# A change to a kernel

A Trainium2 kernel in Tile for eight cores. Each change is traced through the code before it is run; then its result is given, and at the end why.

## The inputs

From the reference program:

~~~python
D_MODEL = 2048
BATCH = 1
SEQ = 256
DEPTH = 1
D_MIX = D_MODEL
D_CONV = D_MIX // 2
CONV_GROUPS = 16
CONV_WIDTH = 3
D_MLSTM = D_MIX - D_CONV
MLSTM_HEADS = 4
MLSTM_HEAD_DIM = D_MLSTM // MLSTM_HEADS
MLSTM_CHUNK = 64
N_KEYS = 128
N_EXPERTS = N_KEYS * N_KEYS
PEER_HEADS = 8
PEER_TOPK = 16
D_KEY = 256
PEER_BLOCK = 128
EPS = 1e-6
D_IN_PROJ = 3 * D_CONV + 4 * D_MLSTM + 2 * MLSTM_HEADS
kernel_name = "hymba_conv_mlstm_peer_layer"
_drawn_inputs = setup_float32
def setup_float32(seed: int = 0) -> dict:
    key = jax.random.key(0)
    ks = jax.random.split(key, 16)
    f32 = jnp.float32
    nrm = lambda k, shape, s: jax.random.normal(k, shape, f32) * s
    x = jax.random.normal(ks[0], (BATCH, SEQ, D_MODEL), f32)
    norm_mix_g = 1.0 + nrm(ks[1], (DEPTH, D_MODEL), 0.02)
    w_in = nrm(ks[2], (DEPTH, D_MODEL, D_IN_PROJ), D_MODEL ** -0.5)
    b_igate = nrm(ks[3], (DEPTH, MLSTM_HEADS), 0.1)
    b_fgate = jnp.linspace(3.0, 6.0, MLSTM_HEADS, dtype=f32)[None, :] + nrm(ks[4], (DEPTH, MLSTM_HEADS), 0.1)
    conv_w = nrm(ks[5], (DEPTH, CONV_WIDTH, D_CONV), CONV_WIDTH ** -0.5)
    mlstm_norm_g = 1.0 + nrm(ks[6], (DEPTH, D_MLSTM), 0.02)
    w_out = nrm(ks[7], (DEPTH, D_MIX, D_MODEL), D_MIX ** -0.5)
    norm_ffn_g = 1.0 + nrm(ks[8], (DEPTH, D_MODEL), 0.02)
    w_query = nrm(ks[9], (DEPTH, D_MODEL, PEER_HEADS * D_KEY), D_MODEL ** -0.5)
    sub_keys_1 = nrm(ks[10], (DEPTH, N_KEYS, D_KEY // 2), (D_KEY // 2) ** -0.5)
    sub_keys_2 = nrm(ks[11], (DEPTH, N_KEYS, D_KEY // 2), (D_KEY // 2) ** -0.5)
    expert_u = nrm(ks[12], (DEPTH, N_EXPERTS, D_MODEL), D_MODEL ** -0.5)
    expert_v = nrm(ks[13], (DEPTH, N_EXPERTS, D_MODEL), PEER_HEADS ** -0.5)
    norm_final_g = 1.0 + nrm(ks[14], (D_MODEL,), 0.02)
    return {"x": x, "norm_mix_g": norm_mix_g, "w_in": w_in, "b_igate": b_igate,
            "b_fgate": b_fgate, "conv_w": conv_w, "mlstm_norm_g": mlstm_norm_g,
            "w_out": w_out, "norm_ffn_g": norm_ffn_g, "w_query": w_query,
            "sub_keys_1": sub_keys_1, "sub_keys_2": sub_keys_2, "expert_u": expert_u,
            "expert_v": expert_v, "norm_final_g": norm_final_g}
def setup_float32(seed=0):
    import zlib
    import numpy as np
    out = dict(_drawn_inputs(seed))
    spreads = {}
    factors = {'b_igate': 200.0, 'mlstm_norm_g': 11.384, 'norm_final_g': 21.516, 'norm_ffn_g': 11.915}
    for name, (base, spread) in spreads.items():
        noise = np.random.default_rng([zlib.crc32(name.encode()), seed]).standard_normal(out[name].shape)
        drawn = base * np.exp(spread * noise) if base else spread * noise
        out[name] = __import__('jax').numpy.asarray(drawn.astype(out[name].dtype))
    for name, factor in factors.items():
        out[name] = (out[name] * factor).astype(out[name].dtype)
    return out
def setup_inputs():
    return {k: jnp.asarray(v).astype(jnp.bfloat16) for k, v in setup_float32(0).items()}
~~~

## The kernel

This version passes the check below.

~~~python
from concourse import mybir, bass
from concourse.kernels.custom_comms.mesh import tile_mesh_allgather_device, tile_mesh_alltoall_device
from contextlib import ExitStack
RG = [list(range(8))]
ALL = ("core_a", "core_b", "hbm")
F32 = mybir.dt.float32
BF = mybir.dt.bfloat16
H = mybir.dt.float16
U32 = mybir.dt.uint32
ACT = mybir.ActivationFunctionType
ALU = mybir.AluOpType
AX = mybir.AxisListType
EPS = 1e-6
KB = 1024
def input_shard_spec():
    return {
        "norm_ffn_g": (None, ALL),
        "mlstm_norm_g": (None, ALL),
        "conv_w": (None, None, ALL),
        "b_igate": (None, ("core_a", "core_b")),
        "b_fgate": (None, ("core_a", "core_b")),
        "w_out": (None, None, ALL),
        "w_query": (None, None, ALL),
        "expert_u": (None, ALL, None),
        "expert_v": (None, ALL, None),
    }
def kernel(tc, ins, outs):
    nc = tc.nc
    V, A, G, T, S = nc.vector, nc.scalar, nc.gpsimd, nc.tensor, nc.sync
    def after(inst, first, sync):
        cls = mybir.DependencyClass.Sync if sync else mybir.DependencyClass.NoSync
        tc.add_manual_dep(inst.ins, first.ins.name, mybir.DependencyInfo(cls, mybir.DependencyReason.DATA), reason="order")
    with ExitStack() as st:
        pool = lambda n, **k: st.enter_context(tc.sbuf_pool(name=n, bufs=1, **k))
        UTp, RV, RU, R2, R3, RWO, RWQ, C = [pool(n) for n in ("UT", "RV", "RU", "R2", "R3", "RWO", "RWQ", "C")]
        ps = st.enter_context(tc.psum_pool(name="ps", bufs=8))
        def bank(name, tag="m", bufs=6):
            return ps.tile([128, 512], F32, name=name, tag=tag, bufs=bufs)
        pid = S.partition_id()
        x_in = ins["x"][0]
        x = [RV.tile([128, 2048], BF, name=f"x{t}", offset=(30 + 4 * t) * KB) for t in range(2)]
        for t in range(2):
            S.dma_start(out=x[t][:], in_=x_in[t * 128:(t + 1) * 128, :])
        rows = C.tile([32, 128], BF, name="rows")
        A.dma_start(out=rows[0:16, :], in_=ins["norm_mix_g"][0].rearrange("(k p) -> k p", p=128))
        A.dma_start(out=rows[16:18, :], in_=ins["norm_ffn_g"][0].rearrange("(k p) -> k p", p=128))
        A.dma_start(out=rows[18:19, :], in_=ins["mlstm_norm_g"][:, :])
        A.dma_start(out=rows[19:22, :], in_=ins["conv_w"][0])
        bias = C.tile([2, 1], BF, name="bias")
        A.dma_start(out=bias[0:1, :], in_=ins["b_igate"][:, :])
        A.dma_start(out=bias[1:2, :], in_=ins["b_fgate"][:, :])
        w_in = ins["w_in"][0].rearrange("(k p) c -> p k c", p=128)
        wg8 = RV.tile([128, 16, 8], BF, name="wg8", offset=28 * KB)
        S.dma_start(out=wg8[:], in_=w_in[:, :, 7168:7176])
        def wgrp(name, off, at, gate=None):
            t = RV.tile([128, 16, 128], BF, name=name, offset=at * KB)
            i = S.dma_start(out=t[:], in_=w_in[:, :, bass.ds(pid * 128 + off, 128)])
            if gate:
                gate(i)
            return t
        wq = wgrp("wq", 3072, 0)
        wk = wgrp("wk", 4096, 4)
        wv = wgrp("wv", 5120, 8)
        wcx = wgrp("wcx", 0, 16)
        wcc = wgrp("wcc", 2048, 20)
        sk = C.tile([128, 2, 128], BF, name="sk")
        A.dma_start(out=sk[:, 0], in_=ins["sub_keys_1"][0])
        A.dma_start(out=sk[:, 1], in_=ins["sub_keys_2"][0])
        idf = C.tile([128, 128], F32, name="idf")
        idb = C.tile([128, 128], BF, name="idb")
        onef = C.tile([128, 128], F32, name="onef")
        oneh = C.tile([128, 128], H, name="oneh")
        oneb = C.tile([128, 128], BF, name="oneb")
        V.memset(onef[:], 1.0)
        V.memset(oneh[:], 1.0)
        mhalf = C.tile([128, 2], F32, name="mhalf")
        V.memset(mhalf[:], -0.5)
        V.memset(oneb[:], 1.0)
        warm = C.tile([128, 1], F32, name="warm")
        A.preload_act_table_set("natural_log_exp_and_others")
        G.affine_select(out=idf[:], in_=onef[:], pattern=[[-1, 128]], compare_op=ALU.is_equal, fill=0.0,
                        base=0, channel_multiplier=1)
        V.tensor_copy(idb[:], idf[:])
        iota = C.tile([128, 128], H, name="iota")
        G.iota(iota[:], pattern=[[1, 128]], base=0, channel_multiplier=0, allow_small_or_imprecise_dtypes=True)
        cap = C.tile([128, 256], F32, name="cap")
        G.memset(cap[:], 0.0)
        G.affine_select(out=cap[:], in_=cap[:], pattern=[[1, 256]], compare_op=ALU.is_ge, fill=-1e30,
                        base=0, channel_multiplier=-1)
        sel = C.tile([128, 16], BF, name="sel")
        selt = C.tile([128, 16], F32, name="selt")
        V.tensor_reduce(out=selt[:], in_=idf[:].rearrange("p (r a) -> p a r", a=16), op=ALU.add, axis=AX.X)
        V.tensor_copy(sel[:], selt[:])
        i16 = C.tile([128, 16, 16], F32, name="i16")
        G.iota(i16[:], pattern=[[0, 16], [1, 16]], base=0, channel_multiplier=0, allow_small_or_imprecise_dtypes=True)
        wb = bank("wb", "t", 2)
        for i in range(24):
            T.matmul(wb[:, 0:128], lhsT=oneb[:], rhs=oneb[:], start=True, stop=True)
        colp = bank("colp", "t", 2)
        col = C.tile([128, 32], F32, name="col")
        colpb = colp[:].bitcast(BF)
        T.transpose(colpb[:, 0:22], rows[0:22, :], idb[0:22, 0:22])
        V.tensor_copy(col[:, 0:22], colpb[:, 0:22])
        gmix, gffn, gml, cw = col[:, 0:16], col[:, 16:18], col[:, 18:19], col[:, 19:22]
        junk = RV.tile([128, 2048], BF, name="junk", offset=46 * KB)
        ss = C.tile([128, 2], F32, name="ss")
        A.activation(junk[:], x[0][:], ACT.Square, accum_out=ss[:, 0:1])
        junk2 = R3.tile([128, 2048], BF, name="junk2", offset=0)
        V.scalar_tensor_tensor(out=junk2[:], in0=x[1][:], scalar=1.0, in1=x[1][:], op0=ALU.mult, op1=ALU.mult,
                               accum_out=ss[:, 1:2])
        rs = C.tile([128, 2], F32, name="rs")
        def rsqrt(out, in_, scale, tmp):
            V.tensor_scalar(out=tmp, in0=in_, scalar1=scale, scalar2=EPS, op0=ALU.mult, op1=ALU.add)
            G.tensor_tensor(out=out, in0=tmp, in1=mhalf[0:tmp.shape[0], 0:tmp.shape[1]], op=ALU.pow)
        tmp2 = C.tile([128, 2], F32, name="tmp2")
        rsqrt(rs[:], ss[:], 1.0 / 2048, tmp2[:])
        dg = C.tile([128, 2, 128], H, name="dg")
        for t in range(2):
            V.tensor_scalar(out=dg[:, t], in0=idf[:], scalar1=rs[:, t:t + 1], scalar2=None, op0=ALU.mult)
        xnT = RV.tile([128, 16, 256], H, name="xnT", offset=38 * KB)
        for k in range(0, 16, 2):
            b = bank(f"xp{k}")
            for j in range(2):
                for t in range(2):
                    o = j * 256 + t * 128
                    T.matmul(b[:, o:o + 128], lhsT=x[t][:, (k + j) * 128:(k + j + 1) * 128], rhs=dg[:, t], start=True, stop=True)
            b3 = b[:].rearrange("p (j f) -> p j f", j=2)
            if (k // 2) % 2 == 0:
                V.tensor_tensor(out=xnT[:, k:k + 2, :], in0=b3, in1=gmix[:, k:k + 2].unsqueeze(2).broadcast_to([128, 2, 256]), op=ALU.mult)
            else:
                for j in range(2):
                    A.activation(xnT[:, k + j, :], b3[:, j], ACT.Copy, scale=gmix[:, k + j:k + j + 1])
        def bcast_tok(colv, nm):
            d2 = C.tile([128, 2, 128], F32, name="d2" + nm, tag="d2")
            for t in range(2):
                V.tensor_scalar(out=d2[:, t], in0=idf[:], scalar1=colv[:, t:t + 1], scalar2=None, op0=ALU.mult)
            b = bank("bc" + nm)
            T.matmul(b[:, 0:256], lhsT=onef[:], rhs=d2[:].rearrange("p a b -> p (a b)"), start=True, stop=True)
            return b[:, 0:256]
        noff = [0]
        def scr(name, shape=(128, 256), dt=F32):
            n = 1
            for q in shape[1:]:
                n *= q
            by = (n * mybir.dt.size(dt) + 31) // 32 * 32
            t = R2.tile(list(shape), dt, name=name, offset=noff[0])
            noff[0] += by
            assert noff[0] <= 24832, noff[0]
            return t
        selr = scr("selr", (2, 2, 128))
        V.tensor_copy(selr[:], idf[0:2, 0:2].unsqueeze(2).broadcast_to([2, 2, 128]))
        pv = V.partition_id()
        wg = C.tile([128, 16, 2], BF, name="wg")
        for i in range(2):
            V.tensor_copy(wg[:, :, i:i + 1], wg8[:, :, bass.ds((pv // 2) + 4 * i, 1)])
        gp = bank("gp")
        for k in range(16):
            T.matmul(gp[0:2, 0:256], lhsT=wg[:, k], rhs=xnT[:, k], start=k == 0, stop=k == 15)
        biasf = C.tile([2, 1], F32, name="biasf")
        V.tensor_copy(biasf[:], bias[:])
        gsb = scr("gsb", (2, 256))
        V.tensor_scalar(out=gsb[:], in0=gp[0:2, 0:256], scalar1=biasf[:, 0:1], scalar2=None, op0=ALU.add)
        gb = bank("gb")
        for i in range(2):
            T.matmul(gb[:, i * 256:(i + 1) * 256], lhsT=selr[:, i], rhs=gsb[:], start=True, stop=True)
        ib, fb = gb[:, 0:256], gb[:, 256:512]
        def proj(w, b, o):
            for k in range(16):
                T.matmul(b[:, o:o + 256], lhsT=w[:, k], rhs=xnT[:, k], start=k == 0, stop=k == 15)
        qk = RV.tile([128, 2, 256], H, name="qk", offset=29 * KB)
        qkp = bank("qkp")
        proj(wq, qkp, 0)
        proj(wk, qkp, 256)
        A.activation(qk[:, 0], qkp[:, 0:256], ACT.Copy)
        V.tensor_scalar(out=qk[:, 1], in0=qkp[:, 256:512], scalar1=1.0 / 16, scalar2=None, op0=ALU.mult)
        QK = RV.tile([128, 8, 512], H, name="QK", offset=50 * KB)
        tile_mesh_allgather_device(tc, QK[:], qk[:].rearrange("p a b -> p (a b)"), "R p f -> S p R f", replica_groups=RG, stream="a")
        vp = bank("vp")
        for l in range(2):
            for k in range(16):
                T.matmul(vp[:, l * 128:(l + 1) * 128], lhsT=xnT[:, k, l * 128:(l + 1) * 128], rhs=wv[:, k], start=k == 0, stop=k == 15)
        vs = scr("vs", (128, 2, 128), H)
        vsi = A.activation(vs[:], vp[:, 0:256].rearrange("p (l f) -> p l f", l=2), ACT.Copy)
        def gated(inst):
            after(inst, vsi, True)
        wcb = wgrp("wcb", 1024, 24, gated)
        wo = wgrp("wo", 6144, 12, gated)
        xown = C.tile([128, 2, 256], BF, name="xown")
        S.dma_start(out=xown[:], in_=x_in.rearrange("(t p) c -> p t c", p=128)[:, :, bass.ds(pid * 256, 256)])
        wout = RWO.tile([128, 16, 256], BF, name="wout", offset=0)
        S.dma_start(out=wout[:], in_=ins["w_out"][0].rearrange("(k p) c -> p k c", p=128))
        VG = RV.tile([128, 8, 256], H, name="VG", offset=58 * KB)
        tile_mesh_allgather_device(tc, VG[:], vs[:].rearrange("p a b -> p (a b)"), "R p f -> S p R f", replica_groups=RG, stream="b")
        lf = scr("lf")
        t1 = scr("t1")
        A.activation(t1[:], fb, ACT.Abs)
        A.activation(t1[:], t1[:], ACT.Exp, scale=-1.0)
        A.activation(t1[:], t1[:], ACT.Ln, bias=1.0)
        V.scalar_tensor_tensor(out=lf[:], in0=fb, scalar=0.0, in1=t1[:], op0=ALU.min, op1=ALU.subtract)
        Bc = scr("Bc")
        V.tensor_tensor_scan(out=Bc[:], data0=onef[:, 0:1].broadcast_to([128, 256]), data1=lf[:], initial=0.0, op0=ALU.mult, op1=ALU.add)
        av = scr("av")
        V.tensor_tensor(out=av[:], in0=ib, in1=Bc[:], op=ALU.subtract)
        Mx = scr("Mx")
        V.tensor_tensor_scan(out=Mx[:], data0=av[:], data1=av[:], initial=0.0, op0=ALU.max, op1=ALU.max)
        acol = C.tile([128, 2], F32, name="acol")
        t2 = scr("t2", (128, 128))
        for l in range(2):
            V.scalar_tensor_tensor(out=t2[:], in0=av[:, l * 128:(l + 1) * 128], scalar=1.0, in1=idf[:], op0=ALU.mult,
                                   op1=ALU.mult, accum_out=acol[:, l:l + 1])
        D = scr("D", (128, 384))
        V.scalar_tensor_tensor(out=D[:, 0:256], in0=Mx[:], scalar=acol[:, 0:1], in1=cap[:], op0=ALU.subtract, op1=ALU.min, reverse0=True)
        V.scalar_tensor_tensor(out=D[:, 256:384], in0=Mx[:, 128:256], scalar=acol[:, 1:2], in1=cap[:, 0:128], op0=ALU.subtract, op1=ALU.min, reverse0=True)
        A.activation(D[:], D[:], ACT.Exp)
        em = scr("em")
        V.tensor_tensor(out=em[:], in0=Bc[:], in1=Mx[:], op=ALU.add)
        A.activation(em[:], em[:], ACT.Exp, scale=-1.0)
        op_ = bank("op")
        proj(wo, op_, 0)
        sg = scr("sg")
        V.tensor_scalar(out=sg[:], in0=op_[:, 0:256], scalar1=-1.0, scalar2=40.0, op0=ALU.mult, op1=ALU.min)
        A.activation(sg[:], sg[:], ACT.Exp)
        A.activation(sg[:], sg[:], ACT.Ln, bias=1.0)
        qks = scr("qks", (128, 2, 512), H)
        V.tensor_copy(qks[:], QK[:, bass.ds((pv // 2) * 2, 2), :])
        vo = scr("vo", (128, 1, 256), H)
        V.tensor_copy(vo[:], VG[:, bass.ds((pv // 2) * 2 + (pv + 1) % 2, 1), :])
        sp = bank("sp")
        for l in range(2):
            o = 256 if l else 0
            n = 128 if l else 256
            for h in range(2):
                T.matmul(sp[:, o:o + n], lhsT=qks[:, h, 256 + l * 128:256 + (l + 1) * 128], rhs=qks[:, h, l * 128:256], start=h == 0, stop=h == 1)
        SD = scr("SD", (128, 384), H)
        V.tensor_tensor(out=SD[:], in0=sp[:, 0:384], in1=D[:], op=ALU.mult)
        hp = bank("hp")
        for v in range(2):
            w0, w1 = (vs[:, 0], vs[:, 1]) if v == 0 else (vo[:, 0, 0:128], vo[:, 0, 128:256])
            T.matmul(hp[:, v * 256:(v + 1) * 256], lhsT=w0, rhs=SD[:, 0:256], start=True, stop=False)
            T.matmul(hp[:, v * 256 + 128:(v + 1) * 256], lhsT=w1, rhs=SD[:, 256:384], start=False, stop=True)
        np_ = bank("np")
        T.matmul(np_[:, 0:256], lhsT=oneh[:], rhs=SD[:, 0:256], start=True, stop=False)
        T.matmul(np_[:, 128:256], lhsT=oneh[:], rhs=SD[:, 256:384], start=False, stop=True)
        den = scr("den")
        V.scalar_tensor_tensor(out=den[:], in0=np_[:, 0:256], scalar=-1.0, in1=em[:], op0=ALU.mult, op1=ALU.max)
        V.tensor_tensor(out=den[:], in0=np_[:, 0:256], in1=den[:], op=ALU.max)
        V.tensor_scalar(out=den[:], in0=den[:], scalar1=1e12, scalar2=1e-3, op0=ALU.min, op1=ALU.mult)
        V.tensor_tensor(out=den[:], in0=den[:], in1=den[:], op=ALU.mult)
        sq = scr("sq", (128, 2, 256), BF)
        A.activation(sq[:], hp[:].rearrange("p (v f) -> p v f", v=2), ACT.Square)
        mp = bank("mp")
        for v in range(2):
            T.matmul(mp[:, 0:256], lhsT=oneb[:], rhs=sq[:, v], start=v == 0, stop=v == 1)
        fs = scr("fs")
        V.scalar_tensor_tensor(out=fs[:], in0=mp[:, 0:256], scalar=1.0 / 256, in1=den[:], op0=ALU.mult, op1=ALU.add)
        A.activation(fs[:], fs[:], ACT.Ln)
        V.scalar_tensor_tensor(out=fs[:], in0=fs[:], scalar=-0.5, in1=sg[:], op0=ALU.mult, op1=ALU.subtract)
        A.activation(fs[:], fs[:], ACT.Exp)
        mT = C.tile([128, 256], H, name="mT")
        V.scalar_tensor_tensor(out=mT[:], in0=hp[:, 0:256], scalar=gml, in1=fs[:], op0=ALU.mult, op1=ALU.mult)
        cxp, ccp = bank("cxp"), bank("cxp")
        proj(wcx, cxp, 0)
        proj(wcc, cxp, 256)
        proj(wcb, ccp, 0)
        cx = scr("cx")
        A.copy(cx[:], cxp[:, 0:256])
        cu = scr("cu", (128, 258))
        V.memset(cu[:, 0:2], 0.0)
        V.tensor_tensor(out=cu[:, 2:258], in0=cxp[:, 256:512], in1=cx[:], op=ALU.mult)
        cy = scr("cy")
        V.tensor_scalar(out=cy[:], in0=cu[:, 0:256], scalar1=cw[:, 0:1], scalar2=None, op0=ALU.mult)
        V.scalar_tensor_tensor(out=cy[:], in0=cu[:, 1:257], scalar=cw[:, 1:2], in1=cy[:], op0=ALU.mult, op1=ALU.add)
        V.scalar_tensor_tensor(out=cy[:], in0=cu[:, 2:258], scalar=cw[:, 2:3], in1=cy[:], op0=ALU.mult, op1=ALU.add)
        cT = C.tile([128, 256], H, name="cT")
        V.tensor_tensor(out=cT[:], in0=ccp[:, 0:256], in1=cy[:], op=ALU.mult)
        sm = C.tile([128, 2], F32, name="sm")
        V.tensor_scalar(out=sm[:], in0=rs[:], scalar1=1.0, scalar2=None, op0=ALU.min)
        ssq = C.tile([128, 2], F32, name="ssq")
        V.scalar_tensor_tensor(out=ssq[:], in0=sm[:], scalar=EPS, in1=sm[:], op0=ALU.mult, op1=ALU.mult)
        sbc = C.tile([128, 256], F32, name="sbc")
        A.copy(sbc[:], bcast_tok(sm, "s"))
        skT = C.tile([128, 2, 128], BF, name="skT")
        skp = bank("skp", "t", 2)
        skpb = skp[:].bitcast(BF)
        for i in range(2):
            T.transpose(skpb[:, i * 128:(i + 1) * 128], sk[:, i], idb[:])
        V.tensor_copy(skT[:], skpb[:, 0:256].rearrange("p (a b) -> p a b", a=2))
        A1 = R3.tile([128, 16, 256], H, name="A1", offset=0)
        tile_mesh_allgather_device(tc, A1[:, 0:8], cT[:], "R p f -> S p R f", replica_groups=RG, stream="a")
        tile_mesh_allgather_device(tc, A1[:, 8:16], mT[:], "R p f -> S p R f", replica_groups=RG, stream="b")
        xm = [bank(f"xm{c}") for c in range(2)]
        for c in range(2):
            for t in range(2):
                T.matmul(xm[c][:, t * 128:(t + 1) * 128], lhsT=xown[:, t, c * 128:(c + 1) * 128], rhs=idb[:], start=t == 0, stop=False)
            for k in range(8):
                T.matmul(xm[c][:, 0:256], lhsT=wout[:, k, c * 128:(c + 1) * 128], rhs=A1[:, k], start=False, stop=False)
        x2 = R2.tile([128, 2, 256], F32, name="x2", offset=16640)
        x2s = R2.tile([128, 2, 256], F32, name="x2s", offset=16640 + 2048)
        x2q = R2.tile([128, 2, 256], BF, name="x2q", offset=16640 + 4096)
        A2 = [R2.tile([128, 8, 260], H, name=f"A2{c}", offset=c * 4160) for c in range(2)]
        e1 = None
        for c in range(2):
            for k in range(8, 16):
                mm = T.matmul(xm[c][:, 0:256], lhsT=wout[:, k, c * 128:(c + 1) * 128], rhs=A1[:, k], start=False, stop=k == 15)
                e1 = e1 or mm
            pay = C.tile([128, 260], H, name=f"pay{c}")
            V.tensor_tensor(out=x2s[:, c], in0=xm[c][:, 0:256], in1=sbc[:], op=ALU.mult)
            A.copy(x2[:, c], xm[c][:, 0:256])
            A.activation(x2q[:, c], x2s[:, c], ACT.Square)
            V.tensor_scalar(out=pay[:, 0:256], in0=x2s[:, c], scalar1=gffn[:, c:c + 1], scalar2=None, op0=ALU.mult)
            s2p = bank("s2p")
            for t in range(2):
                T.matmul(s2p[:, t:t + 1], lhsT=x2q[:, c, t * 128:(t + 1) * 128], rhs=oneb[:, 0:1], start=True, stop=True)
            V.tensor_copy(pay[:, 256:260].bitcast(F32), s2p[:, 0:2])
            tile_mesh_allgather_device(tc, A2[c][:].bitcast(U32), pay[:].bitcast(U32), "R p f -> S p R f", replica_groups=RG, stream="ab"[c])
        wqry = RWQ.tile([128, 16, 256], BF, name="wqry", offset=0)
        after(S.dma_start(out=wqry[:], in_=ins["w_query"][0].rearrange("(k p) c -> p k c", p=128)), e1, True)
        qp = [bank(f"qp{h}") for h in range(2)]
        q0 = None
        for c in range(2):
            for h in range(2):
                for r in range(8):
                    mm = T.matmul(qp[h][:, 0:256], lhsT=wqry[:, 2 * r + c, h * 128:(h + 1) * 128], rhs=A2[c][:, r, 0:256],
                                  start=c == 0 and r == 0, stop=c == 1 and r == 7)
            q0 = mm
        ssr = C.tile([128, 2, 2], F32, name="ssr")
        for c in range(2):
            V.tensor_reduce(out=ssr[:, c], in_=A2[c][:, :, 256:260].bitcast(F32).rearrange("p r t -> p t r"), op=ALU.add, axis=AX.X)
        ss2 = C.tile([128, 2], F32, name="ss2")
        V.tensor_tensor(out=ss2[:], in0=ssr[:, 0], in1=ssr[:, 1], op=ALU.add)
        e2 = V.scalar_tensor_tensor(out=ss2[:], in0=ss2[:], scalar=1.0 / 2048, in1=ssq[:], op0=ALU.mult, op1=ALU.add)
        r2 = C.tile([128, 2], F32, name="r2")
        G.tensor_tensor(out=r2[:], in0=ss2[:], in1=mhalf[:], op=ALU.pow)
        rbc = R2.tile([128, 256], F32, name="rbc", offset=16640 + 5120)
        rbh = C.tile([128, 256], H, name="rbh")
        rb = bcast_tok(r2, "r")
        V.tensor_copy(rbh[:], rb)
        A.copy(rbc[:], rb)
        q2T = R3.tile([128, 2, 256], H, name="q2T", offset=6 * KB)
        for h in range(2):
            V.tensor_tensor(out=q2T[:, h], in0=qp[h][:, 0:256], in1=rbc[:], op=ALU.mult)
        xn2 = R2.tile([128, 16, 256], H, name="xn2", offset=8448)
        for c in range(2):
            for r in range(0, 8, 2):
                V.tensor_tensor(out=xn2[:, c * 8 + r:c * 8 + r + 2], in0=A2[c][:, r:r + 2, 0:256],
                                in1=rbh[:].unsqueeze(1).broadcast_to([128, 2, 256]), op=ALU.mult)
        scp = bank("scp")
        sc3 = scp[:].rearrange("p (g n) -> p g n", g=4)
        for t in range(2):
            for h in range(2):
                T.matmul(sc3[:, 2 * t + h], lhsT=q2T[:, h, t * 128:(t + 1) * 128], rhs=skT[:, h], start=True, stop=True)
        xt = bank("xt")
        for t in range(2):
            for c in range(2):
                T.transpose(xt[:, t * 256 + c * 128:t * 256 + (c + 1) * 128], x2[:, c, t * 128:(t + 1) * 128], idf[:])
        x2t = RV.tile([128, 2, 256], BF, name="x2t", offset=62 * KB)
        A.copy(x2t[:], xt[:].rearrange("p (t f) -> p t f", t=2))
        x2tok = [RWO.tile([16, 8, 256], BF, name=f"x2tok{t}", offset=4 * KB * t) for t in range(2)]
        for t in range(2):
            tile_mesh_alltoall_device(tc, x2tok[t][:], x2t[:, t], "R (S a) c -> S a R c", replica_groups=RG, stream="c")
        rep = R3.tile([128, 4, 128], F32, name="rep", offset=0)
        v16 = C.tile([128, 4, 16], F32, name="v16")
        x16 = C.tile([128, 4, 16], U32, name="x16")
        for g in range(4):
            V.max(v16[:, g, 0:8], sc3[:, g])
            V.max_index(x16[:, g, 0:8], v16[:, g, 0:8], sc3[:, g])
            V.match_replace(rep[:, g], v16[:, g, 0:8], sc3[:, g], -3.0e38)
            V.max(v16[:, g, 8:16], rep[:, g])
            V.max_index(x16[:, g, 8:16], v16[:, g, 8:16], rep[:, g])
        xf = C.tile([128, 4, 16], F32, name="xf")
        V.tensor_copy(xf[:], x16[:])
        cand = R3.tile([128, 2, 16, 16], F32, name="cand", offset=2 * KB)
        cand2 = R3.tile([128, 2, 256], F32, name="cand2", offset=4 * KB)
        sc = C.tile([128, 2, 16], F32, name="sc")
        ci = C.tile([128, 2, 16], U32, name="ci")
        for t in range(2):
            V.tensor_tensor(out=cand[:, t], in0=v16[:, 2 * t].unsqueeze(2).broadcast_to([128, 16, 16]),
                            in1=v16[:, 2 * t + 1].unsqueeze(1).broadcast_to([128, 16, 16]), op=ALU.add)
            cf = cand[:, t].rearrange("p a b -> p (a b)")
            V.max(sc[:, t, 0:8], cf)
            V.max_index(ci[:, t, 0:8], sc[:, t, 0:8], cf)
            V.match_replace(cand2[:, t], sc[:, t, 0:8], cf, -3.0e38)
            V.max(sc[:, t, 8:16], cand2[:, t])
            V.max_index(ci[:, t, 8:16], sc[:, t, 8:16], cand2[:, t])
        D3 = C.tile([128, 2, 3, 16], F32, name="D3")
        se = C.tile([128, 2, 16], F32, name="se")
        V.tensor_tensor(out=se[:], in0=sc[:], in1=sc[:, :, 0:1].broadcast_to([128, 2, 16]), op=ALU.subtract)
        ge = C.tile([128, 2, 16], F32, name="ge")
        A.activation(ge[:], se[:], ACT.Exp)
        ab = C.tile([128, 2, 2, 16], U32, name="ab")
        abf = C.tile([128, 2, 2, 16], F32, name="abf")
        V.tensor_scalar(out=ab[:, :, 0], in0=ci[:], scalar1=4, scalar2=None, op0=ALU.logical_shift_right)
        V.tensor_scalar(out=ab[:, :, 1], in0=ci[:], scalar1=15, scalar2=None, op0=ALU.bitwise_and)
        V.tensor_copy(abf[:], ab[:])
        eq = [R3.tile([128, 16, 16], F32, name=f"eq{i}", offset=(6 + i) * KB) for i in range(2)]
        for t in range(2):
            for i in range(2):
                e = eq[i]
                V.tensor_tensor(out=e[:], in0=i16[:], in1=abf[:, t, i].unsqueeze(2).broadcast_to([128, 16, 16]), op=ALU.is_equal)
                V.tensor_tensor(out=e[:], in0=e[:], in1=xf[:, 2 * t + i].unsqueeze(1).broadcast_to([128, 16, 16]), op=ALU.mult)
                V.tensor_reduce(out=D3[:, t, i], in_=e[:], op=ALU.add, axis=AX.X)
        gz = C.tile([128, 2], F32, name="gz")
        V.tensor_reduce(out=gz[:], in_=ge[:], op=ALU.add, axis=AX.X)
        V.reciprocal(gz[:], gz[:])
        V.tensor_tensor(out=D3[:, :, 2], in0=ge[:], in1=gz[:].unsqueeze(2).broadcast_to([128, 2, 16]), op=ALU.mult)
        ut = [UTp.tile([128, 16, 128], BF, name=f"ut{e}") for e in range(16)]
        un, und = [], []
        for e in range(16):
            t = RU.tile([128, 2048], BF, name=f"un{e}", offset=(e % 4) * 4 * KB)
            i = S.dma_start(out=t[:], in_=ins["expert_u"][0, e * 128:(e + 1) * 128, :])
            if 1 <= e < 4:
                after(i, e1, True)
            if e >= 4:
                after(i, e2, True)
            un.append(t)
            und.append(i)
        act = R2.tile([128, 16, 256], H, name="act", offset=16640)
        apm = []
        def act_pair(e):
            for ee in (e, e + 1):
                for h in range(2):
                    b = bank("up", "t", 2)
                    bb = b[:].bitcast(BF)
                    for k in range(8):
                        T.transpose(bb[:, k * 128:(k + 1) * 128], un[ee][:, (h * 8 + k) * 128:(h * 8 + k + 1) * 128], idb[:])
                    o = ut[ee][:, h * 8:(h + 1) * 8].rearrange("p k e -> p (k e)")
                    if ee < 4 and h == 0:
                        V.tensor_copy(o, bb)
                    else:
                        A.activation(o, bb, ACT.Copy)
            b = bank("ap")
            for j in range(2):
                for c in range(2):
                    for r in range(8):
                        mm = T.matmul(b[:, j * 256:(j + 1) * 256], lhsT=ut[e + j][:, 2 * r + c], rhs=xn2[:, c * 8 + r],
                                      start=c == 0 and r == 0, stop=c == 1 and r == 7)
                apm.append(mm)
            A.activation(act[:, e:e + 2], b[:].rearrange("p (j f) -> p j f", j=2), ACT.Gelu)
        for e in range(0, 6, 2):
            act_pair(e)
        T3 = R3.tile([16, 3, 256], H, name="T3", offset=0)
        for f in range(3):
            b = bank("t3")
            for t in range(2):
                after(T.transpose(b[0:16, t * 128:(t + 1) * 128], D3[:, t, f], idf[:]), apm[-1], False)
            V.tensor_copy(T3[:, f], b[0:16, 0:256])
        P3 = C.tile([128, 3, 32], H, name="P3")
        tile_mesh_alltoall_device(tc, P3[:], T3[:], "R k f (S t) -> S (R k) f t", replica_groups=RG, stream="a")
        P3f = C.tile([128, 3, 32], F32, name="P3f")
        e3 = V.tensor_copy(P3f[:], P3[:])
        vv, vd = [], []
        vin = ins["expert_v"][0].rearrange("(e p) c -> p e c", p=128)
        for d in range(4):
            t = RV.tile([128, 16, 512], BF, name=f"vv{d}", offset=d * 16 * KB)
            for g in range(4):
                i = S.dma_start(out=t[:, 4 * g:4 * g + 4], in_=vin[:, 4 * g:4 * g + 4, d * 512:(d + 1) * 512])
                n = len(vd)
                if n == 0:
                    after(i, e2, True)
                elif n < 8:
                    after(i, vd[n - 1], True)
                else:
                    after(i, vd[n - 2], True)
                    if n == 8:
                        after(i, e3, True)
                vd.append(i)
            vv.append(t)
        Gs = R3.tile([128, 128, 32], H, name="Gs", offset=0)
        def dense(j):
            ob = R2.tile([128, 4, 128], H, name=f"ob{j}", offset=(j % 4) * 2 * KB)
            oa = R2.tile([128, 4, 128], H, name=f"oa{j}", offset=(j % 4) * 2 * KB + KB)
            b = bank("gg")
            for u in range(4):
                tk = 4 * j + u
                V.tensor_scalar(out=ob[:, u], in0=iota[:], scalar1=P3f[:, 1, tk:tk + 1], scalar2=None, op0=ALU.is_equal)
                V.tensor_scalar(out=oa[:, u], in0=iota[:], scalar1=P3f[:, 0, tk:tk + 1], scalar2=P3f[:, 2, tk:tk + 1], op0=ALU.is_equal, op1=ALU.mult)
                mm = T.matmul(b[:, u * 128:(u + 1) * 128], lhsT=ob[:, u], rhs=oa[:, u], start=True, stop=True)
                after(mm, apm[-1], False)
            A.activation(Gs[:, :, 4 * j:4 * j + 4], b[:].rearrange("p (u i) -> p i u", u=4), ACT.Copy)
        act_pair(6)
        for n in range(4):
            act_pair(8 + 2 * n)
            if n < 2:
                for j in range(4):
                    dense(4 * n + j)
        Gr = RWQ.tile([128, 8, 16, 32], H, name="Gr", offset=0)
        tile_mesh_alltoall_device(tc, Gr[:].rearrange("p r i t -> p r (i t)"), Gs[:].rearrange("p (s i) t -> p s (i t)", s=8), replica_groups=RG, stream="a")
        for i in range(16):
            V.tensor_tensor(out=act[:, i].rearrange("p (r t) -> p r t", r=8), in0=act[:, i].rearrange("p (r t) -> p r t", r=8),
                            in1=Gr[:, :, i], op=ALU.mult)
        gfin = R3.tile([16, 2048], BF, name="gfin", offset=0)
        S.dma_start(out=gfin[:], in_=ins["norm_final_g"][:].unsqueeze(0).broadcast_to([16, 2048]))
        zz, FF = {}, {}
        for t in range(2):
            zz[t] = (RU.tile([16, 4, 512], F32, name=f"z{t}", offset=0), RU.tile([16, 2048], BF, name=f"Fo{t}", offset=(8 + 4 * t) * KB),
                     C.tile([16, 4], F32, name=f"zs{t}"))
        def consume(t, d, YR, dep):
            z, Fo, zs = zz[t]
            zb = bank("zb")
            mm = T.matmul(zb[0:16, :], lhsT=sel[:], rhs=YR[:], start=True, stop=True)
            if dep is not None:
                after(mm, dep, False)
            V.tensor_tensor(out=z[:, d], in0=zb[0:16, :], in1=x2tok[t][:, 2 * d:2 * d + 2].rearrange("p a b -> p (a b)"), op=ALU.add)
            zj = R3.tile([16, 512], BF, name=f"zj{t}{d}", offset=(4 + d) * KB)
            A.activation(zj[:], z[:, d], ACT.Square, accum_out=zs[:, d:d + 1])
            V.tensor_tensor(out=z[:, d], in0=z[:, d], in1=gfin[:, d * 512:(d + 1) * 512], op=ALU.mult)
            if d == 3:
                zr = C.tile([16, 1], F32, name=f"zr{t}")
                V.tensor_reduce(out=zr[:], in_=zs[:], op=ALU.add, axis=AX.X)
                zt = C.tile([16, 1], F32, name=f"zt{t}")
                rsqrt(zr[:], zr[:], 1.0 / 2048, zt[:])
                V.tensor_scalar(out=Fo[:, 0:1024], in0=z[:, 0:2].rearrange("p a b -> p (a b)"), scalar1=zr[:, 0:1], scalar2=None, op0=ALU.mult)
                A.activation(Fo[:, 1024:2048], z[:, 2:4].rearrange("p a b -> p (a b)"), ACT.Copy, scale=zr[:, 0:1])
                F = R2.tile([128, 2048], BF, name=f"F{t}", offset=4 * t * KB)
                tile_mesh_allgather_device(tc, F[:], Fo[:], "R a c -> S (R a) c", replica_groups=RG, stream="c")
                S.dma_start(out=outs[0][0, t * 128:(t + 1) * 128, :], in_=F[:])
        pend = []
        for t in range(2):
            for d in range(4):
                n = (t * 4 + d) % 4
                b = bank("yp")
                for i in range(16):
                    mm = T.matmul(b[:], lhsT=act[:, i, t * 128:(t + 1) * 128], rhs=vv[d][:, i], start=i == 0, stop=i == 15)
                if len(pend) == 2:
                    consume(*pend.pop(0), mm)
                Y = R2.tile([128, 512], BF, name=f"Y{t}{d}", offset=8448 + n * KB)
                V.tensor_copy(Y[:, 0:256], b[:, 0:256])
                A.activation(Y[:, 256:512], b[:, 256:512], ACT.Copy)
                YR = R2.tile([128, 512], BF, name=f"YR{t}{d}", offset=8448 + (4 + n) * KB)
                tile_mesh_alltoall_device(tc, YR[:], Y[:], "R (S a) c -> S (R a) c", replica_groups=RG, stream="ab"[d % 2])
                pend.append((t, d, YR))
        for q in pend:
            consume(*q, None)
~~~

## The check

Each version is built for the chip and then run in the instruction-level simulator with its race detector on. The run must end, and the outputs must be finite and agree with the reference within bounds. A version can fail by a data race, a semaphore race, a deadlock, NaN or inf, wrong values, a read of memory that it has not written, or a refusal by the build. The simulator fills memory that was never written with NaN and refuses most reads of bytes that still belong to an earlier tile. Tile gives a tile its slot at its first write; tiles of one tag take their slots in the order in which the code first writes them, while other ready work may be reordered; a deadlock over slots is found when the kernel is built. The race detector takes semaphore waits and drains, with what follows from them, as order. Queue order serves between TensorE's matmuls and transposes, except in the row-tile case below; on another engine it does not order a compute instruction's write after an earlier compute instruction's read, whatever the distance. It also counts as data races, when nothing orders them, two engines on one PSUM bank and 32-partition quadrant, reads included; two matmuls from different row tiles of one tiling mode into one bank and quadrant; and two Pool instructions in which different Q7 cores both read or both write the same 16 partitions, the cores being counted from each operand's start partition. A wait on an engine's compute instruction covers its earlier compute instructions. Most reads of SBUF or PSUM bytes last written under another tensor's name are refused, padding included.

## Change 1, to the kernel above

~~~diff
--- before.py
+++ after.py
@@ -41,14 +41,12 @@
         x = [RV.tile([128, 2048], BF, name=f"x{t}", offset=(30 + 4 * t) * KB) for t in range(2)]
         for t in range(2):
             S.dma_start(out=x[t][:], in_=x_in[t * 128:(t + 1) * 128, :])
-        rows = C.tile([32, 128], BF, name="rows")
-        A.dma_start(out=rows[0:16, :], in_=ins["norm_mix_g"][0].rearrange("(k p) -> k p", p=128))
-        A.dma_start(out=rows[16:18, :], in_=ins["norm_ffn_g"][0].rearrange("(k p) -> k p", p=128))
-        A.dma_start(out=rows[18:19, :], in_=ins["mlstm_norm_g"][:, :])
-        A.dma_start(out=rows[19:22, :], in_=ins["conv_w"][0])
+        A.preload_act_table_set("natural_log_exp_and_others")
+        rowa = C.tile([16, 128], BF, name="rowa")
+        A.dma_start(out=rowa[:], in_=ins["norm_mix_g"][0].rearrange("(k p) -> k p", p=128))
         bias = C.tile([2, 1], BF, name="bias")
-        A.dma_start(out=bias[0:1, :], in_=ins["b_igate"][:, :])
-        A.dma_start(out=bias[1:2, :], in_=ins["b_fgate"][:, :])
+        G.dma_start(out=bias[0:1, :], in_=ins["b_igate"][:, :])
+        G.dma_start(out=bias[1:2, :], in_=ins["b_fgate"][:, :])
         w_in = ins["w_in"][0].rearrange("(k p) c -> p k c", p=128)
         wg8 = RV.tile([128, 16, 8], BF, name="wg8", offset=28 * KB)
         S.dma_start(out=wg8[:], in_=w_in[:, :, 7168:7176])
@@ -61,11 +59,8 @@
         wq = wgrp("wq", 3072, 0)
         wk = wgrp("wk", 4096, 4)
         wv = wgrp("wv", 5120, 8)
+        wo = wgrp("wo", 6144, 12)
         wcx = wgrp("wcx", 0, 16)
-        wcc = wgrp("wcc", 2048, 20)
-        sk = C.tile([128, 2, 128], BF, name="sk")
-        A.dma_start(out=sk[:, 0], in_=ins["sub_keys_1"][0])
-        A.dma_start(out=sk[:, 1], in_=ins["sub_keys_2"][0])
         idf = C.tile([128, 128], F32, name="idf")
         idb = C.tile([128, 128], BF, name="idb")
         onef = C.tile([128, 128], F32, name="onef")
@@ -76,8 +71,6 @@
         mhalf = C.tile([128, 2], F32, name="mhalf")
         V.memset(mhalf[:], -0.5)
         V.memset(oneb[:], 1.0)
-        warm = C.tile([128, 1], F32, name="warm")
-        A.preload_act_table_set("natural_log_exp_and_others")
         G.affine_select(out=idf[:], in_=onef[:], pattern=[[-1, 128]], compare_op=ALU.is_equal, fill=0.0,
                         base=0, channel_multiplier=1)
         V.tensor_copy(idb[:], idf[:])
@@ -93,21 +86,32 @@
         V.tensor_copy(sel[:], selt[:])
         i16 = C.tile([128, 16, 16], F32, name="i16")
         G.iota(i16[:], pattern=[[0, 16], [1, 16]], base=0, channel_multiplier=0, allow_small_or_imprecise_dtypes=True)
+        rowb = C.tile([8, 128], BF, name="rowb")
+        G.dma_start(out=rowb[0:2, :], in_=ins["norm_ffn_g"][0].rearrange("(k p) -> k p", p=128))
+        G.dma_start(out=rowb[2:3, :], in_=ins["mlstm_norm_g"][:, :])
+        G.dma_start(out=rowb[3:6, :], in_=ins["conv_w"][0])
+        sk = C.tile([128, 2, 128], BF, name="sk")
+        G.dma_start(out=sk[:, 0], in_=ins["sub_keys_1"][0])
+        G.dma_start(out=sk[:, 1], in_=ins["sub_keys_2"][0])
         wb = bank("wb", "t", 2)
         for i in range(24):
             T.matmul(wb[:, 0:128], lhsT=oneb[:], rhs=oneb[:], start=True, stop=True)
-        colp = bank("colp", "t", 2)
-        col = C.tile([128, 32], F32, name="col")
-        colpb = colp[:].bitcast(BF)
-        T.transpose(colpb[:, 0:22], rows[0:22, :], idb[0:22, 0:22])
-        V.tensor_copy(col[:, 0:22], colpb[:, 0:22])
-        gmix, gffn, gml, cw = col[:, 0:16], col[:, 16:18], col[:, 18:19], col[:, 19:22]
+        def columns(rows, n, nm):
+            p = bank("colp" + nm, "t", 2)[:].bitcast(BF)
+            T.transpose(p[:, 0:n], rows[0:n, :], idb[0:n, 0:n])
+            c = C.tile([128, n], F32, name="col" + nm)
+            V.tensor_copy(c[:], p[:, 0:n])
+            return c
+        gmix = columns(rowa, 16, "a")
         junk = RV.tile([128, 2048], BF, name="junk", offset=46 * KB)
         ss = C.tile([128, 2], F32, name="ss")
+        ssh = C.tile([128, 1], F32, name="ssh")
         A.activation(junk[:], x[0][:], ACT.Square, accum_out=ss[:, 0:1])
-        junk2 = R3.tile([128, 2048], BF, name="junk2", offset=0)
-        V.scalar_tensor_tensor(out=junk2[:], in0=x[1][:], scalar=1.0, in1=x[1][:], op0=ALU.mult, op1=ALU.mult,
+        junk2 = R3.tile([128, 1024], BF, name="junk2", offset=0)
+        V.scalar_tensor_tensor(out=junk2[:], in0=x[1][:, 0:1024], scalar=1.0, in1=x[1][:, 0:1024], op0=ALU.mult, op1=ALU.mult,
                                accum_out=ss[:, 1:2])
+        A.activation(junk[:, 0:1024], x[1][:, 1024:2048], ACT.Square, accum_out=ssh[:])
+        V.tensor_tensor(out=ss[:, 1:2], in0=ss[:, 1:2], in1=ssh[:], op=ALU.add)
         rs = C.tile([128, 2], F32, name="rs")
         def rsqrt(out, in_, scale, tmp):
             V.tensor_scalar(out=tmp, in0=in_, scalar1=scale, scalar2=EPS, op0=ALU.mult, op1=ALU.add)
@@ -183,14 +187,18 @@
         vsi = A.activation(vs[:], vp[:, 0:256].rearrange("p (l f) -> p l f", l=2), ACT.Copy)
         def gated(inst):
             after(inst, vsi, True)
+        wcc = wgrp("wcc", 2048, 20, gated)
         wcb = wgrp("wcb", 1024, 24, gated)
-        wo = wgrp("wo", 6144, 12, gated)
         xown = C.tile([128, 2, 256], BF, name="xown")
-        S.dma_start(out=xown[:], in_=x_in.rearrange("(t p) c -> p t c", p=128)[:, :, bass.ds(pid * 256, 256)])
+        gated(S.dma_start(out=xown[:], in_=x_in.rearrange("(t p) c -> p t c", p=128)[:, :, bass.ds(pid * 256, 256)]))
         wout = RWO.tile([128, 16, 256], BF, name="wout", offset=0)
-        S.dma_start(out=wout[:], in_=ins["w_out"][0].rearrange("(k p) c -> p k c", p=128))
+        gated(S.dma_start(out=wout[:], in_=ins["w_out"][0].rearrange("(k p) c -> p k c", p=128)))
         VG = RV.tile([128, 8, 256], H, name="VG", offset=58 * KB)
         tile_mesh_allgather_device(tc, VG[:], vs[:].rearrange("p a b -> p (a b)"), "R p f -> S p R f", replica_groups=RG, stream="b")
+        op_ = bank("op")
+        proj(wo, op_, 0)
+        cxp = bank("cxp")
+        proj(wcx, cxp, 0)
         lf = scr("lf")
         t1 = scr("t1")
         A.activation(t1[:], fb, ACT.Abs)
@@ -215,8 +223,6 @@
         em = scr("em")
         V.tensor_tensor(out=em[:], in0=Bc[:], in1=Mx[:], op=ALU.add)
         A.activation(em[:], em[:], ACT.Exp, scale=-1.0)
-        op_ = bank("op")
-        proj(wo, op_, 0)
         sg = scr("sg")
         V.tensor_scalar(out=sg[:], in0=op_[:, 0:256], scalar1=-1.0, scalar2=40.0, op0=ALU.mult, op1=ALU.min)
         A.activation(sg[:], sg[:], ACT.Exp)
@@ -257,9 +263,10 @@
         V.scalar_tensor_tensor(out=fs[:], in0=fs[:], scalar=-0.5, in1=sg[:], op0=ALU.mult, op1=ALU.subtract)
         A.activation(fs[:], fs[:], ACT.Exp)
         mT = C.tile([128, 256], H, name="mT")
-        V.scalar_tensor_tensor(out=mT[:], in0=hp[:, 0:256], scalar=gml, in1=fs[:], op0=ALU.mult, op1=ALU.mult)
-        cxp, ccp = bank("cxp"), bank("cxp")
-        proj(wcx, cxp, 0)
+        colb = columns(rowb, 6, "b")
+        gffn, cw = colb[:, 0:2], colb[:, 3:6]
+        V.scalar_tensor_tensor(out=mT[:], in0=hp[:, 0:256], scalar=colb[:, 2:3], in1=fs[:], op0=ALU.mult, op1=ALU.mult)
+        ccp = bank("ccp")
         proj(wcc, cxp, 256)
         proj(wcb, ccp, 0)
         cx = scr("cx")
@@ -292,7 +299,7 @@
         for c in range(2):
             for t in range(2):
                 T.matmul(xm[c][:, t * 128:(t + 1) * 128], lhsT=xown[:, t, c * 128:(c + 1) * 128], rhs=idb[:], start=t == 0, stop=False)
-            for k in range(8):
+            for k in range(8, 16):
                 T.matmul(xm[c][:, 0:256], lhsT=wout[:, k, c * 128:(c + 1) * 128], rhs=A1[:, k], start=False, stop=False)
         x2 = R2.tile([128, 2, 256], F32, name="x2", offset=16640)
         x2s = R2.tile([128, 2, 256], F32, name="x2s", offset=16640 + 2048)
@@ -300,8 +307,8 @@
         A2 = [R2.tile([128, 8, 260], H, name=f"A2{c}", offset=c * 4160) for c in range(2)]
         e1 = None
         for c in range(2):
-            for k in range(8, 16):
-                mm = T.matmul(xm[c][:, 0:256], lhsT=wout[:, k, c * 128:(c + 1) * 128], rhs=A1[:, k], start=False, stop=k == 15)
+            for k in range(8):
+                mm = T.matmul(xm[c][:, 0:256], lhsT=wout[:, k, c * 128:(c + 1) * 128], rhs=A1[:, k], start=False, stop=k == 7)
                 e1 = e1 or mm
             pay = C.tile([128, 260], H, name=f"pay{c}")
             V.tensor_tensor(out=x2s[:, c], in0=xm[c][:, 0:256], in1=sbc[:], op=ALU.mult)
@@ -322,7 +329,7 @@
                 for r in range(8):
                     mm = T.matmul(qp[h][:, 0:256], lhsT=wqry[:, 2 * r + c, h * 128:(h + 1) * 128], rhs=A2[c][:, r, 0:256],
                                   start=c == 0 and r == 0, stop=c == 1 and r == 7)
-            q0 = mm
+            q0 = q0 or mm
         ssr = C.tile([128, 2, 2], F32, name="ssr")
         for c in range(2):
             V.tensor_reduce(out=ssr[:, c], in_=A2[c][:, :, 256:260].bitcast(F32).rearrange("p r t -> p t r"), op=ALU.add, axis=AX.X)
@@ -331,19 +338,11 @@
         e2 = V.scalar_tensor_tensor(out=ss2[:], in0=ss2[:], scalar=1.0 / 2048, in1=ssq[:], op0=ALU.mult, op1=ALU.add)
         r2 = C.tile([128, 2], F32, name="r2")
         G.tensor_tensor(out=r2[:], in0=ss2[:], in1=mhalf[:], op=ALU.pow)
+        q2T = R3.tile([128, 2, 256], H, name="q2T", offset=6 * KB)
+        V.tensor_copy(q2T[:, 0], qp[0][:, 0:256])
+        A.copy(q2T[:, 1], qp[1][:, 0:256])
         rbc = R2.tile([128, 256], F32, name="rbc", offset=16640 + 5120)
-        rbh = C.tile([128, 256], H, name="rbh")
-        rb = bcast_tok(r2, "r")
-        V.tensor_copy(rbh[:], rb)
-        A.copy(rbc[:], rb)
-        q2T = R3.tile([128, 2, 256], H, name="q2T", offset=6 * KB)
-        for h in range(2):
-            V.tensor_tensor(out=q2T[:, h], in0=qp[h][:, 0:256], in1=rbc[:], op=ALU.mult)
-        xn2 = R2.tile([128, 16, 256], H, name="xn2", offset=8448)
-        for c in range(2):
-            for r in range(0, 8, 2):
-                V.tensor_tensor(out=xn2[:, c * 8 + r:c * 8 + r + 2], in0=A2[c][:, r:r + 2, 0:256],
-                                in1=rbh[:].unsqueeze(1).broadcast_to([128, 2, 256]), op=ALU.mult)
+        A.copy(rbc[:], bcast_tok(r2, "r"))
         scp = bank("scp")
         sc3 = scp[:].rearrange("p (g n) -> p g n", g=4)
         for t in range(2):
@@ -386,7 +385,8 @@
         se = C.tile([128, 2, 16], F32, name="se")
         V.tensor_tensor(out=se[:], in0=sc[:], in1=sc[:, :, 0:1].broadcast_to([128, 2, 16]), op=ALU.subtract)
         ge = C.tile([128, 2, 16], F32, name="ge")
-        A.activation(ge[:], se[:], ACT.Exp)
+        for t in range(2):
+            A.activation(ge[:, t], se[:, t], ACT.Exp, scale=r2[:, t:t + 1])
         ab = C.tile([128, 2, 2, 16], U32, name="ab")
         abf = C.tile([128, 2, 2, 16], F32, name="abf")
         V.tensor_scalar(out=ab[:, :, 0], in0=ci[:], scalar1=4, scalar2=None, op0=ALU.logical_shift_right)
@@ -408,36 +408,43 @@
         for e in range(16):
             t = RU.tile([128, 2048], BF, name=f"un{e}", offset=(e % 4) * 4 * KB)
             i = S.dma_start(out=t[:], in_=ins["expert_u"][0, e * 128:(e + 1) * 128, :])
-            if 1 <= e < 4:
-                after(i, e1, True)
-            if e >= 4:
-                after(i, e2, True)
+            after(i, e1 if e == 0 else q0, True)
             un.append(t)
             und.append(i)
         act = R2.tile([128, 16, 256], H, name="act", offset=16640)
-        apm = []
-        def act_pair(e):
-            for ee in (e, e + 1):
-                for h in range(2):
-                    b = bank("up", "t", 2)
-                    bb = b[:].bitcast(BF)
-                    for k in range(8):
-                        T.transpose(bb[:, k * 128:(k + 1) * 128], un[ee][:, (h * 8 + k) * 128:(h * 8 + k + 1) * 128], idb[:])
-                    o = ut[ee][:, h * 8:(h + 1) * 8].rearrange("p k e -> p (k e)")
-                    if ee < 4 and h == 0:
-                        V.tensor_copy(o, bb)
-                    else:
-                        A.activation(o, bb, ACT.Copy)
-            b = bank("ap")
-            for j in range(2):
-                for c in range(2):
-                    for r in range(8):
-                        mm = T.matmul(b[:, j * 256:(j + 1) * 256], lhsT=ut[e + j][:, 2 * r + c], rhs=xn2[:, c * 8 + r],
-                                      start=c == 0 and r == 0, stop=c == 1 and r == 7)
-                apm.append(mm)
-            A.activation(act[:, e:e + 2], b[:].rearrange("p (j f) -> p j f", j=2), ACT.Gelu)
-        for e in range(0, 6, 2):
-            act_pair(e)
+        apm, apb = [], []
+        def upose(e):
+            for h in range(2):
+                b = bank("up", "t", 2)
+                bb = b[:].bitcast(BF)
+                for k in range(8):
+                    m = T.transpose(bb[:, k * 128:(k + 1) * 128], un[e][:, (h * 8 + k) * 128:(h * 8 + k + 1) * 128], idb[:])
+                    if len(apm) > 0:
+                        after(m, apm[-1], False)
+                o = ut[e][:, h * 8:(h + 1) * 8].rearrange("p k e -> p (k e)")
+                if h == 0 and (e < 2 or e > 10):
+                    V.tensor_copy(o, bb)
+                else:
+                    A.activation(o, bb, ACT.Copy)
+        def act_one(e):
+            if e < 15:
+                upose(e + 1)
+            if e % 2 == 0:
+                apb.append(bank("ap"))
+            b = apb[-1]
+            j = e % 2
+            for c in range(2):
+                for r in range(8):
+                    mm = T.matmul(b[:, j * 256:(j + 1) * 256], lhsT=ut[e][:, 2 * r + c], rhs=A2[c][:, r, 0:256],
+                                  start=c == 0 and r == 0, stop=c == 1 and r == 7)
+            apm.append(mm)
+            if j == 1:
+                b3 = b[:].rearrange("p (j f) -> p j f", j=2)
+                V.tensor_tensor(out=b3, in0=b3, in1=rbc[:].unsqueeze(1).broadcast_to([128, 2, 256]), op=ALU.mult)
+                A.activation(act[:, e - 1:e + 1], b3, ACT.Gelu)
+        upose(0)
+        for e in range(5):
+            act_one(e)
         T3 = R3.tile([16, 3, 256], H, name="T3", offset=0)
         for f in range(3):
             b = bank("t3")
@@ -467,8 +474,8 @@
             vv.append(t)
         Gs = R3.tile([128, 128, 32], H, name="Gs", offset=0)
         def dense(j):
-            ob = R2.tile([128, 4, 128], H, name=f"ob{j}", offset=(j % 4) * 2 * KB)
-            oa = R2.tile([128, 4, 128], H, name=f"oa{j}", offset=(j % 4) * 2 * KB + KB)
+            ob = R2.tile([128, 4, 128], H, name=f"ob{j}", offset=8448 + (j % 4) * 2 * KB)
+            oa = R2.tile([128, 4, 128], H, name=f"oa{j}", offset=8448 + (j % 4) * 2 * KB + KB)
             b = bank("gg")
             for u in range(4):
                 tk = 4 * j + u
@@ -477,12 +484,10 @@
                 mm = T.matmul(b[:, u * 128:(u + 1) * 128], lhsT=ob[:, u], rhs=oa[:, u], start=True, stop=True)
                 after(mm, apm[-1], False)
             A.activation(Gs[:, :, 4 * j:4 * j + 4], b[:].rearrange("p (u i) -> p i u", u=4), ACT.Copy)
-        act_pair(6)
-        for n in range(4):
-            act_pair(8 + 2 * n)
-            if n < 2:
-                for j in range(4):
-                    dense(4 * n + j)
+        for e in range(5, 16):
+            act_one(e)
+            if 7 <= e < 15:
+                dense(e - 7)
         Gr = RWQ.tile([128, 8, 16, 32], H, name="Gr", offset=0)
         tile_mesh_alltoall_device(tc, Gr[:].rearrange("p r i t -> p r (i t)"), Gs[:].rearrange("p (s i) t -> p s (i t)", s=8), replica_groups=RG, stream="a")
         for i in range(16):
~~~

### Trace

1. The hunks, in order.
   - Input loads: `rows` splits into `rowa` [16,128] and `rowb` [8,128]. Bias, `rowb` and `sk` loads go to the Pool queue, and the table preload moves up.
   - `wo` loads early into RV at 12 KB. `wcc`, `xown` and `wout` become gated on `vsi`.
   - `columns` replaces the single transpose. It takes two banks of tag "t" and makes tiles `cola` and `colb`.
   - The square sum of `x[1]` is halved between Vector and Scalar, with new tile `ssh`.
   - `op_` and `cxp` projections move earlier. `ccp` becomes a separately named bank call.
   - The out projection does k = 8..15 first, then k = 0..7. `q0` becomes the last matmul of the c = 0 pass.
   - `q2T` becomes an unscaled copy, and `ge` gets `scale=r2`. `xn2` and `rbh` go, while `rbc` stays in R2 at 16640 + 5120.
   - The `un` loads wait on `e1` or `q0`. `act_pair` becomes `upose` and `act_one`. `ap` banks are multiplied by `rbc` before Gelu.
   - `ob` and `oa` move to R2 at 8448 and up. The `dense` calls interleave with e = 7..14.

2. Column loads. `T.transpose(p[:, 0:n], rows[0:n, :], idb[0:n, 0:n])` reads rowa[0:16] and rowb[0:6]. Rows 0:2, 2:3 and 3:6 of `rowb` are all written by the three Pool DMAs. `gffn = colb[:, 0:2]`, `colb[:, 2:3]` and `cw = colb[:, 3:6]` match that order. The bf16 transpose writes even counts, 16 and 6, at unit step, so the word pairing the Trainium skill warns of on the PSUM page leaves each element in place. Closed.

3. Square sum. `junk[:, 0:1024]` is rewritten by the same engine, and `ssh` is written whole before `V.tensor_tensor(out=ss[:, 1:2], ...)`. Tile tracks both. The halves 0:1024 and 1024:2048 cover `x[1]` once. Closed.

4. Banks of tag "m" in the mLSTM part. Could holding `cxp` from before the gate maths exhaust six slots? Live at worst near `proj(wcb, ccp, 0)` are cxp, hp, ccp and possibly sp, np and mp, which is six. `gb` ends at `av` and `op_` at `sg`, neither of which needs a later bank. `sp`, `np` and `mp` are emptied by readers that precede `ccp`. No cycle. `proj(wcc, cxp, 256)` starts a new group in the bank whose columns 0:256 already finished; `first_mm` clears bits, not data. Closed.

5. RV places: `wo` 12–16, `wcx` 16–20, `wcc` 20–24, `wcb` 24–28, `wg8` from 28 (256 bytes), `qk` from 29, `x` 30–38 KB. No overlap among the live ones. Closed by the offsets.

6. Out projection. First matmul on `xm[c]` has `start=t == 0`. The t = 1 columns find clear bits and overwrite; the sixteen k then add, and the last is k == 7. A1[:, 8:16] is `mT` and A1[:, 0:8] is `cT`, with `wout[:, k]` indexed alike. The sum is unchanged. Closed.

7. Query scaling. `r2` is a positive per-token factor, so top-k on unscaled scores picks the same indices. `A.activation(ge[:, t], se[:, t], ACT.Exp, scale=r2[:, t:t + 1])` puts it back, with token t*128 + p on partition p. Closed.

8. R2 in the expert phase, in bytes.
   - A2[0] is 0..4160 and A2[1] is 4160..8320. Both are now read until e = 15.
   - `ob`/`oa` run 8448..16640, with four pairs of 2 KB. They clear A2, so that move fits.
   - `act` is at 16640 with 16 × 256 × 2 = 8192 bytes, so 16640..24832.
   - `rbc` is at 16640 + 5120 = 21760 with 256 × 4 = 1024 bytes, so 21760..22784.
   - x2 (16640..18688), x2s (..20736) and x2q (..21760) are last used by the transposes, the `pay` multiplies and the square sums.

   So `rbc` lies inside `act`: offset 5120 into it, 512 bytes per index, is act[:, 10] and act[:, 11].

9. Does any read of `rbc` remain after the first write of `act`? Before the change its readers were the two `q2T` multiplies, ahead of everything in `act`. Now `V.tensor_tensor(out=b3, in0=b3, in1=rbc[:]...)` reads it at e = 1, 3, 5, ..., 15, eight times. `act` is first written by `A.activation(act[:, e - 1:e + 1], b3, ACT.Gelu)` at e = 1. The lifetimes overlap.

10. Consequence by hand. `act` gets its place at its first write, Gelu at e = 1. The place holds `rbc`, whose release depends on all its accessors, so Gelu(1) waits for the multiplies of e = 3..15. Can these run without Gelu(1)?
    - Each pair has its own `ap` bank: e = 0, 2, 4, 6, 8, 10, 12, 14, eight in all. Each is released only after its Gelu, because Gelu is its last reader.
    - All Gelus write `act`, so none runs before it has its place.
    - Tag "m" has `bufs=6`. `ap` for e = 0, 2, 4 take three. The three `t3` banks drain through `V.tensor_copy(T3[:, f], ...)`. Then e = 6 takes a fourth, e = 8 a fifth and e = 10 a sixth, with `gg` banks draining between.
    - After e = 10 `dense(3)` asks for a `gg` bank while six `ap` banks are held. The `ap` bank of e = 12 would also be a seventh.

    The multiplies at e = 13 and e = 15 therefore never get their bank, `rbc` is never released, and Gelu(1) never starts. That is a closed cycle over slots.

11. The alternative reading: if `act` were granted its bytes regardless, Gelu at e = 11 would write act[:, 10:12] over `rbc`, and the multiply at e = 13 would read bytes last written under another name. That would be a refused read instead. Slot assignment at first write with release after all accessors favours the cycle.

12. Remaining expert code. `upose(e + 1)` uses tag "t" and drains through copies that do not need `act`. The `un` DMA for e = 4 reuses un0's bytes after `upose(0)`. The multiply has one PSUM input, one SBUF input and an fp32 PSUM output, which the Trainium skill's PSUM page allows for VectorE. The group for j = 1 starts after that for j = 0 has finished. No further fault.

13. Weighing. The `rbc`/`act` overlap is certain on every schedule, since both offsets are fixed and the reads reach e = 15. It is met when slots are assigned, at the first Gelu. The expected outcome is a deadlock found at build, with a refused read of overwritten bytes as the second possibility.

Verdict before the run: it deadlocks (chance of passing: 4 in 100).

### Result

The version deadlocked.

~~~text
concourse.bass_interp.DeadlockException: Deadlock detected!
Tile F0_1832 (needed by I-1834, InstRemoteDMABroadcastHostgenTriggerAnt from custom_comms/mesh.py::135) is waiting for a slot of tag 'offset=0 bytes=4096 bufs=1 align_bytes=32' of pool 'R2' (bufs=1); live tiles on the bytes of that tag's free slots: A20_599.
Tile act_846 (needed by I-941, InstActivation from kernel.py::444) is waiting for a slot of tag 'offset=16640 bytes=8192 bufs=1 align_bytes=32' of pool 'R2' (bufs=1); live tiles on the bytes of that tag's free slots: rbc_694.
Tile gfin_1641 (needed by I-1642, InstDMACopy from kernel.py::497) is waiting for a slot of tag 'offset=0 bytes=4096 bufs=1 align_bytes=32' of pool 'R3' (bufs=1); live tiles on the bytes of that tag's free slots: Gs_1096.
Tile YR01_1696 (needed by I-1698, InstRemoteDMABroadcastHostgenTriggerAnt from custom_comms/mesh.py::135) is waiting for a slot of tag 'offset=13568 bytes=1024 bufs=1 align_bytes=32' of pool 'R2' (bufs=1); all of that tag's slots are held by oa6_1532.
Tile gg_1372 (needed by I-1375, InstMatmult from kernel.py::484) is waiting for a slot of tag 'm' of pool 'ps' (bufs=6); all of that tag's slots are held by ap_1037, ap_1155, ap_1246, ap_1353, ap_887, ap_962.
Tile ob7_1584 (needed by I-1587, InstTensorScalarPtr from kernel.py::482) is waiting for a slot of tag 'offset=14592 bytes=1024 bufs=1 align_bytes=32' of pool 'R2' (bufs=1); all of that tag's slots are held by ob3_1370.
Tile oa7_1585 (needed by I-1588, InstTensorScalarPtr from kernel.py::483) is waiting for a slot of tag 'offset=15616 bytes=1024 bufs=1 align_bytes=32' of pool 'R2' (bufs=1); all of that tag's slots are held by oa3_1371.
If the tiles on a line above must be live at the same time, raise bufs= for their tag or give some of them another tag.
If tiles on the same bytes must be live at the same time, give one of them other bytes, for example with offset= or a larger ring window.
[cut]
~~~

## Trying a fix

Steps 8 to 10 found it: `act_846` needs the 8192 bytes at 16640 held by `rbc_694`, whose multiplies run to e = 15, while six `ap` banks fill tag 'm' and stop `gg_1372`. `rbc` needs bytes outside `act`; dead `sbc` has exactly its 1024.

~~~diff
--- before.py
+++ after.py
@@ -285,5 +285,5 @@
         ssq = C.tile([128, 2], F32, name="ssq")
         V.scalar_tensor_tensor(out=ssq[:], in0=sm[:], scalar=EPS, in1=sm[:], op0=ALU.mult, op1=ALU.mult)
-        sbc = C.tile([128, 256], F32, name="sbc")
+        sbc = C.tile([128, 256], F32, name="sbc", tag="tokbc")
         A.copy(sbc[:], bcast_tok(sm, "s"))
         skT = C.tile([128, 2, 128], BF, name="skT")
@@ -342,5 +342,5 @@
         V.tensor_copy(q2T[:, 0], qp[0][:, 0:256])
         A.copy(q2T[:, 1], qp[1][:, 0:256])
-        rbc = R2.tile([128, 256], F32, name="rbc", offset=16640 + 5120)
+        rbc = C.tile([128, 256], F32, name="rbc", tag="tokbc")
         A.copy(rbc[:], bcast_tok(r2, "r"))
         scp = bank("scp")
~~~

The first Gelu can take `act` once x2, x2s and x2q are done, so the `ap` banks drain in pairs. `sbc` is last read by the two `x2s` multiplies, on which `r2` and hence `rbc` depend, so the shared slot makes no cycle and C grows by nothing. The message is cut, and the hidden risks are a race or a rounding fault in the reordered expert phase, whose tail has not yet run. A pass is the likelier outcome. Chance of passing: 79 in 100.

The patched version passed the check.

The pass confirms that the first Gelu gets its place once `rbc` is off the bytes of `act`; the patched version was not run on a chip. The patch cures the fault for the check. It gives up no overlap or part of the change, since `rbc` already follows the `x2s` reads of `sbc` through its data. The cause's "8192 bytes at 16640 held by `rbc_694`" is too wide: `rbc` holds 1024 of them.

## Why change 1 failed

By the check's description, a tile takes its slot at its first write. The message's `live tiles on the bytes` adds that a tile placed by offset then waits for every live tile on its bytes, even one that covers only part of them. In the passing kernel the same two offsets stood together. What protected them was the readers: only the two `q2T` multiplies read `rbc`, and neither depends on `act`.

On a chip. The build stops while the instructions are being ordered, so no program exists and nothing reaches a chip.

The trace in hindsight. The forecast was right. Steps 8 to 10 decided it and hold: the byte sum that puts `rbc` inside `act`, the eight late reads, and the six `ap` banks held when `dense(3)` asks for a `gg` bank. Step 11 left a refused read open as an alternative; the result settles it in favour of the cycle. The closures of steps 4 and 12 are borne out only as far as the patched version, which keeps those lines, passed the same check.

To carry over. When a change adds later readers to a tile with a fixed `offset=`, add up which other tiles cover those bytes. A later first write on them waits for the new last read, which is only a delay unless that read depends on the write. Check that it does not, whether through its data, through an added order edge, or through banks that only the blocked writer releases, as here.
